# A change to a kernel

A Trainium2 kernel in Tile. Each change is traced through the code before it is run; then its result is given, and at the end why.

## The inputs

From the reference program:

~~~python
D_MODEL = 2048
BATCH = 1
SEQ = 256
DEPTH = 1
ATT_HEADS = 8
ATT_KV_HEADS = 2
HEAD_DIM = 128
IDX_HEADS = 8
IDX_DIM = 64
TOPK_MAX = 256
Q_BLOCK = 128
ROPE_THETA = 10000.0
ATT_SCALE = HEAD_DIM ** -0.5
IDX_SCALE = (IDX_HEADS * IDX_DIM) ** -0.5
HG_HEADS = 8
HG_KEY_DIM = 128
HG_VAL_DIM = 128
HG_CHUNK = 64
N_GROUPS = 4
EXPERTS_PER_GROUP = 8
N_EXPERTS = N_GROUPS * EXPERTS_PER_GROUP
EXPERT_FF = D_MODEL // 4
EPS = 1e-6
IN_SPLITS = (ATT_HEADS * HEAD_DIM, ATT_KV_HEADS * HEAD_DIM, ATT_KV_HEADS * HEAD_DIM,
             IDX_HEADS * IDX_DIM, IDX_DIM, IDX_HEADS,
             HG_HEADS * HG_KEY_DIM, HG_HEADS * HG_KEY_DIM, HG_HEADS * HG_VAL_DIM, HG_HEADS * HG_VAL_DIM,
             D_MODEL, D_MODEL)
IN_WIDTH = sum(IN_SPLITS)
kernel_name = 'hybrid_dsa_hgrn2_hmoe_block'
_first_inputs = setup_inputs
_narrow_inputs = setup_inputs
~~~

The reference program's inputs, by name, type and shape:

~~~text
x: float32 [1, 256, 2048]
c: float32 [1, 2048]
positions: int32 [1, 256]
w_ada: float32 [1, 2048, 12288]
b_ada: float32 [1, 12288]
g_norm1: float32 [1, 2048]
w_in: float32 [1, 2048, 10312]
g_head: float32 [1, 8, 128]
hg_lower_bounds: float32 [2, 1024]
w_attn_up: float32 [1, 1024, 2048]
w_hgrn_up: float32 [1, 1024, 2048]
w_out: float32 [1, 2048, 2048]
g_norm2: float32 [1, 2048]
w_router_group: float32 [1, 2048, 4]
b_router_group: float32 [1, 4]
w_router_expert: float32 [1, 2048, 32]
b_router_expert: float32 [1, 32]
w_exp_gate: float32 [1, 32, 2048, 512]
w_exp_up: float32 [1, 32, 2048, 512]
w_exp_down: float32 [1, 32, 512, 2048]
g_final: float32 [2048]
~~~

## The kernel

This version passes the check below. Parts that the changes do not touch are left out, as marked.

~~~python
from contextlib import ExitStack
import numpy as np
import concourse.bass as bass
from concourse import mybir
F32 = mybir.dt.float32
F32R = mybir.dt.float32r
I32 = mybir.dt.int32
AF = mybir.ActivationFunctionType
OP = mybir.AluOpType
AX = mybir.AxisListType
PSUM = bass.MemoryType.PSUM
D = 2048
S = 256
KT = D // 128
EPS = 1e-6
ATT_SCALE = 128 ** -0.5
IDX_SCALE = 512 ** -0.5
TOPK = 64
NEG = -1.0e30
LOWEST = -3.0e38
TAKEN = -3.3e38
C_HQ, C_HF, C_HI, C_HOG, C_GA, C_GH = 2120, 3144, 4168, 5192, 6216, 8264
N_EXP, CAP, FF = 32, 64, 512
R2 = 5
def _two_pi():
    parts, rest = [], 2 * np.pi
    for _ in range(2):
        m, e = np.frexp(rest)
        p = float(np.ldexp(np.floor(m * 4096), e - 12))
        parts.append(p)
        rest -= p
    return parts + [float(np.float32(rest))]
TWO_PI = _two_pi()
K_ID, K_IOTA, K_KEEP = 0, 128, 192
K_U, K_V, K_SU, K_NC, K_INV, K_CH, K_N = 192, 320, 448, 576, 704, 800, 802
# ... lines 36 to 38 left out
    same = (i[:, None] // 64) == (i[None, :] // 64)
# ... lines 40 to 44 left out
    for c0, dim in ((K_INV, 128), (K_INV + 64, 64)):
# ... lines 46 to 50 left out
class Block:
    def __init__(self, nc, tc, a, tap=None):
        self.nc, self.tc, self.a = nc, tc, a
        self.tap = tap or (lambda name, ap: None)
        with ExitStack() as ctx:
            self.ctx = ctx
            self.cst = ctx.enter_context(tc.tile_pool(name="cst", bufs=1))
            self.big = ctx.enter_context(tc.tile_pool(name="big", bufs=1))
            self.psum = ctx.enter_context(tc.tile_pool(name="ps", bufs=1, space=PSUM))
            self.n = 0
            self.sec = "a"
            with tc.tile_pool(name="dense", bufs=1, reuse_waits="tile") as self.dn:
# ... lines 63 to 69 left out
            with tc.tile_pool(name="moe", bufs=1, reuse_waits="tile") as self.moe:
                self.experts()
    def name(self, s):
        self.n += 1
        return f"{self.sec}_{s}{self.n}"
    def t8(self, shape, dt=F32):
        return self.big.tile(shape, dt, name=self.name("t8"), tag="t8", bufs=8)
    def t2(self, shape, dt=F32, tag="t2"):
        return self.dn.tile(shape, dt, name=self.name("t2"), tag=tag, bufs=25)
    def t1(self, shape, dt=F32):
        return self.dn.tile(shape, dt, name=self.name("t1"), tag="t1", bufs=6)
    def sm(self, shape, dt=F32):
        n = int(np.prod(shape[1:]))
        return self.dn.tile(shape, dt, name=self.name("sm"), tag="sm" if n <= 32 else "smm", bufs=48 if n <= 32 else 4)
    def keep(self, shape, dt=F32):
        return self.cst.tile(shape, dt, name=self.name("c"))
    def keepd(self, shape, dt=F32):
        return self.dn.tile(shape, dt, name=self.name("d"))
    def step(self, n=1):
        sec = self.sec
        for _ in range(n):
            while self.side:
                try:
                    next(self.side[0])
                    break
                except StopIteration:
                    self.side.pop(0)
        self.sec = sec
    def acc(self):
        return self.psum.tile([128, 512], F32, name=self.name("acc"), tag="acc", bufs=4)
    def misc(self):
        return self.psum.tile([128, 512], F32, name=self.name("ps"), tag="misc", bufs=3)
    def adabank(self):
        return self.psum.tile([128, 512], F32, name=self.name("ada"), tag="ada", bufs=1)
    def unit(self, src, shape):
        t = self.big.tile(shape, F32, name=self.name("u"), tag="ring", bufs=4)
        self.nc.sync.dma_start(t, src)
        return t
    def rsqrt(self, v, n):
        nc = self.nc
        sh = self.sm([128, 32], I32)
        nc.vector.tensor_scalar(sh[:, :n], v.bitcast(I32), 1, None, op0=OP.logical_shift_right)
        yi = self.sm([128, 32], I32)
        nc.vector.tensor_scalar(yi[:, :n], sh[:, :n], -1.0, float(0x5F3759DF), op0=OP.mult, op1=OP.add)
        y = yi.bitcast(F32)[:, :n]
        t = self.sm([128, 32])
        for _ in range(3):
            nc.vector.tensor_mul(t[:, :n], y, y)
            nc.vector.tensor_mul(t[:, :n], t[:, :n], v)
            nc.vector.tensor_scalar(t[:, :n], t[:, :n], -0.5, 1.5, op0=OP.mult, op1=OP.add)
            nc.vector.tensor_mul(y, y, t[:, :n])
        return y
    def mean_eps(self, ss, n):
        v = self.sm([128, 32])
        self.nc.vector.tensor_scalar(v[:, :ss.shape[-1]], ss, 1.0 / n, EPS, op0=OP.mult, op1=OP.add)
        return v[:, :ss.shape[-1]]
    def split_psum(self, ps, hi, lo, scale=1.0):
        nc = self.nc
        nc.scalar.activation(hi, ps, AF.Copy, scale=scale)
        if scale == 1.0:
            nc.vector.tensor_sub(lo, ps, hi.bitcast(F32))
        else:
            nc.vector.scalar_tensor_tensor(lo, ps, scale, hi.bitcast(F32), op0=OP.mult, op1=OP.subtract)
    def split_w(self, raw, n):
        nc = self.nc
        hi = self.dn.tile([128, 2, n], F32R, name=self.name("wr"), tag="wr", bufs=3)
        lo = self.dn.tile([128, 2, n], F32R, name=self.name("wl"), tag="wl", bufs=3)
        nc.scalar.activation(hi, raw, AF.Copy)
        nc.vector.tensor_sub(lo, raw, hi.bitcast(F32))
        return hi, lo
    def product(self, src, nk, c0, n, left, ps):
        nc = self.nc
        v = src.rearrange("(j p) c -> p j c", p=128)
        for u in range(nk // 4):
            raw = self.unit(v[:, 4 * u:4 * u + 4, c0:c0 + n], [128, 4, n])
            for q in range(2):
                hi, lo = self.split_w(raw[:, 2 * q:2 * q + 2, :], n)
                for jj in range(2):
                    j = 4 * u + 2 * q + jj
                    for t in range(2):
                        lr, ll = left(j, t)
                        self.three(ps[t][:, :n], lr, ll, hi[:, jj, :], lo[:, jj, :], j == 0, j == nk - 1)
            self.next_ada()
            self.step()
    def three(self, out, lr, ll, hi, lo, start, stop):
        mm = self.nc.tensor.matmul
        mm(out, lr, hi, start=start, stop=False)
        mm(out, lr, lo, start=False, stop=False)
        mm(out, ll, hi, start=False, stop=stop)
    def prepare(self):
# ... lines 160 to 164 left out
        crow = self.dn.tile([16, 128], F32, name="crow")
        nc.sync.dma_start(crow, a["c"].rearrange("o (r f) -> (o r) f", f=128))
        nc.sync.dma_start(k, a["consts"][:, 0:K_KEEP])
        rows = self.dn.tile([128, 128], F32, name="rows")
# ... lines 169 to 177 left out
        grow = self.dn.tile([16, 128], F32, name="grow")
        q.dma_start(grow, a["g_final"].rearrange("(r f) -> r f", f=128))
        self.k = k
        self.ident = k[:, K_ID:K_ID + 128]
        self.U, self.V, self.SU, self.NC = [kd[:, i - K_KEEP:i - K_KEEP + 128] for i in (K_U, K_V, K_SU, K_NC)]
# ... lines 183 to 190 left out
        ps = self.misc()
# ... lines 192 to 198 left out
        self.mod = {n: self.keep([128, 16]) for n in ("sc2", "sh2", "gt1", "gt2")}
# ... lines 200 to 205 left out
        ps = self.misc()
# ... lines 207 to 230 left out
        ps = self.misc()
        nc.tensor.transpose(ps[:, :16], grow, self.ident[:16, :16])
        self.gfin = self.keep([128, 16])
# ... lines 234 to 239 left out
        mx = self.t1([8, 128])
# ... lines 241 to 249 left out
        ps = self.misc()
# ... lines 251 to 254 left out
    def ada_turn(self, ps):
        nc = self.nc
        part = self.t2([128, 512])
        nc.scalar.activation(part, ps, AF.Copy)
        tp = self.misc()
        for i in range(4):
            nc.tensor.transpose(tp[:, i * 128:(i + 1) * 128], part[:, i * 128:(i + 1) * 128], self.ident)
        return tp.rearrange("p (i c r) -> p i c r", i=4, c=4)
# ... lines 263 to 279 left out
    def first_columns(self):
# ... lines 281 to 286 left out
        self.zi = [self.dn.tile([128, 584], F32, name=self.name("zi"), tag="zi", bufs=2) for _ in range(2)]
# ... lines 288 to 305 left out
        for g in range(4):
            ps = bank[g]
            v = self.ada_turn(ps)[:, :, :, 0]
            G = self.sm([128, 4, 2])
# ... lines 310 to 352 left out
    def left_h(self, j, t):
        s = slice(t * 128, (t + 1) * 128)
        return self.hr[j // 8][:, j % 8, s], self.hl[j // 8][:, j % 8, s]
    def rope_tables(self):
# ... lines 357 to 359 left out
        for t in range(2):
# ... lines 361 to 379 left out
            self.sin.append(sin)
    def rope(self, z, heads, half, t, c0):
        nc = self.nc
        n = heads * 2 * half
# ... lines 384 to 395 left out
    def attention(self):
# ... lines 397 to 470 left out
        self.yaT = [self.t8([128, 8, 256], F32R) for _ in range(2)]
        for t in range(2):
            nk = 128 * (t + 1)
            for g in range(2):
# ... lines 475 to 481 left out
                P = []
                for i2 in range(2):
# ... lines 484 to 490 left out
                    L = self.t2([128, 2, 256])
# ... lines 492 to 518 left out
        self.tap("yaT", self.yaT[0].bitcast(F32))
    def dense_columns(self, c0):
        ps = [self.acc(), self.acc()]
        self.product(self.a["w_in"][0], KT, c0, 512, self.left_h, ps)
        return ps
    def gate2(self, dst, ps, tmp):
        self.nc.scalar.activation(tmp, ps, AF.Tanh, scale=0.5)
        self.nc.vector.scalar_tensor_tensor(dst, tmp, 1.0, ps, op0=OP.add, op1=OP.mult)
    def middle_columns(self):
        self.sec = "hcol"
        nc, a = self.nc, self.a
        self.og = [[None] * 2 for _ in range(2)]
        self.f = [[None] * 2 for _ in range(2)]
        self.v = [[None] * 2 for _ in range(2)]
        for hh in range(2):
            AB = []
# ... lines 535 to 540 left out
            A, B = AB
# ... lines 542 to 571 left out
    def heads(self, x):
        return x.rearrange("p (h d) -> p h d", d=128)
    def hgrn(self):
# ... lines 575 to 583 left out
        self.yhT = [self.t8([128, 8, 256], F32R) for _ in range(2)]
        state = [None, None]
        late = []
        for hh in range(2):
            for t in range(2):
# ... lines 589 to 611 left out
                T = []
# ... lines 613 to 663 left out
        for t, hh, on, r in late:
# ... lines 665 to 677 left out
    def spread(self, col, ps):
        nc = self.nc
        dg = self.t2([128, 512])
        for i in range(4):
            nc.vector.tensor_scalar(dg[:, i * 128:(i + 1) * 128], self.ident, col[:, i:i + 1], None, op0=OP.mult)
        nc.tensor.matmul(ps, self.ones, dg, start=True, stop=True)
    def gates(self):
        self.sec = "gate"
        self.sig = [[None] * 8 for _ in range(2)]
        for c in range(8):
            ps = self.dense_columns(C_GA + 512 * c)
            for t in range(2):
                g = self.t2([128, 512])
                self.nc.scalar.activation(g, ps[t], AF.Tanh, scale=0.5)
                self.sig[t][c] = g
    def left_of(self, pair):
        def left(j, t):
            s = slice(t * 128, (t + 1) * 128)
            return pair[0][:, j, s], pair[1][:, j, s]
        return left
    def left_m(self, j, t):
        s = slice(t * 128, (t + 1) * 128)
        return self.mT[j // 8][0][:, j % 8, s], self.mT[j // 8][1][:, j % 8, s]
    def merge(self):
        self.sec = "up"
        nc, a = self.nc, self.a
        self.sec = "up"
        self.mT = [[self.t8([128, 8, 256], F32R) for _ in range(2)] for _ in range(2)]
        for c in range(4):
            pa = [self.acc(), self.acc()]
            self.product(a["w_attn_up"][0], 8, 512 * c, 512, self.left_of(self.yaT), pa)
            ph = [self.acc(), self.acc()]
            self.product(a["w_hgrn_up"][0], 8, 512 * c, 512, self.left_of(self.yhT), ph)
            for t in range(2):
                m, m2 = self.sig[t][c], self.sig[t][4 + c]
                nc.vector.scalar_tensor_tensor(m, m, 1.0, pa[t], op0=OP.add, op1=OP.mult)
                nc.vector.scalar_tensor_tensor(m2, m2, 1.0, ph[t], op0=OP.add, op1=OP.mult)
                nc.vector.tensor_add(m, m, m2)
                ps = self.misc()
                for i in range(4):
                    nc.tensor.transpose(ps[:, i * 128:(i + 1) * 128], m[:, i * 128:(i + 1) * 128], self.ident)
                s = slice(t * 128, (t + 1) * 128)
                g, j = c // 2, 4 * (c % 2)
                self.split_psum(self.heads(ps), self.mT[g][0][:, j:j + 4, s], self.mT[g][1][:, j:j + 4, s], scale=0.5)
    def router_weights(self):
        nc, a = self.nc, self.a
        q = nc.gpsimd
        wr = self.keepd([128, KT, 36])
        q.dma_start(wr[:, :, 0:4], a["w_router_group"][0].rearrange("(j p) e -> p j e", p=128))
        q.dma_start(wr[:, :, 4:36], a["w_router_expert"][0].rearrange("(j p) e -> p j e", p=128))
        br = self.keepd([128, 36])
        q.dma_start(br[:, 0:4], a["b_router_group"].to_broadcast([128, 4]))
        q.dma_start(br[:, 4:36], a["b_router_expert"].to_broadcast([128, 32]))
        self.wr, self.br = wr, br
    def router_bias(self):
        nc = self.nc
        sh2, G2 = self.mod["sh2"], self.mod["sc2"]
        nc.vector.tensor_mul(G2, G2, self.cols[:, 112:128])
        tr = self.sm([128, 36])
        nc.vector.tensor_scalar(tr, self.wr[:, 0, :], sh2[:, 0:1], None, op0=OP.mult)
        for j in range(1, KT):
            nc.vector.scalar_tensor_tensor(tr, self.wr[:, j, :], sh2[:, j:j + 1], tr, op0=OP.mult, op1=OP.add)
        ps = self.misc()
        nc.tensor.matmul(ps[:, 0:36], self.ones, tr, start=True, stop=True)
        nc.vector.tensor_add(self.br, self.br, ps[:, 0:36])
        nc.vector.tensor_mul(self.wr, self.wr, G2[:, :, None].to_broadcast([128, KT, 36]))
    def project(self):
# ... lines 745 to 747 left out
        self.x2 = [self.t8([128, D]) for _ in range(2)]
        ss = [self.sm([128, 4]) for _ in range(2)]
        rt = self.misc()
        for c in range(4):
            s = slice(512 * c, 512 * c + 512)
            gp = self.misc()
            self.spread(self.mod["gt1"][:, 4 * c:4 * c + 4], gp)
            gt = self.t2([128, 512])
            nc.scalar.activation(gt, gp, AF.Copy)
            ps = [self.acc(), self.acc()]
            self.product(a["w_out"][0], KT, 512 * c, 512, self.left_m, ps)
            for t in range(2):
                x = self.t2([128, 512])
                nc.gpsimd.dma_start(x, a["x"][0, t * 128:(t + 1) * 128, s])
                x2 = self.x2[t][:, s]
                nc.vector.tensor_mul(x2, ps[t], gt)
                nc.vector.tensor_add(x2, x2, x)
                scr = self.t2([128, 512])
                nc.scalar.activation(scr, x2, AF.Square, accum_out=ss[t][:, c:c + 1])
                tp = self.misc()
                for i in range(4):
                    nc.tensor.transpose(tp[:, i * 128:(i + 1) * 128], x2[:, i * 128:(i + 1) * 128], self.ident)
                xT = self.t2([128, 512])
                nc.vector.tensor_copy(xT, tp)
                for i in range(4):
                    nc.tensor.matmul(rt[:, 64 * t:64 * t + 36], xT[:, i * 128:(i + 1) * 128], self.wr[:, 4 * c + i, :],
                                     start=c == 0 and i == 0 and t == 0, stop=c == 3 and i == 3, skip_group_check=True)
        rstd = self.keep([128, 2])
        v = self.sm([128, 2])
        for t in range(2):
            nc.vector.tensor_reduce(v[:, t:t + 1], ss[t], axis=AX.X, op=OP.add)
        r = self.rsqrt(self.mean_eps(v, D), 2)
        nc.vector.tensor_copy(rstd, r)
        self.rstd = rstd
        self.route(rt)
    def route(self, rt):
        self.sec = "route"
        nc = self.nc
        T = lambda *s: self.sm([128, 2] + list(s))
        B = lambda x, *s: x.to_broadcast([128, 2] + list(s))
        V = nc.vector
        down = self.k[:, K_IOTA:K_IOTA + 8]
        lg = T(36)
        for t in range(2):
            V.scalar_tensor_tensor(lg[:, t, :], rt[:, 64 * t:64 * t + 36], self.rstd[:, t:t + 1], self.br, op0=OP.mult, op1=OP.add)
        self.tap("lg", lg)
        def first(values, n):
            mx = T(1)
            V.tensor_reduce(mx, values, axis=AX.X, op=OP.max)
            eq = T(n)
            V.tensor_tensor(eq, values, B(mx, n), op=OP.is_equal)
            w = T(n)
            V.tensor_scalar(w, down[:, None, 0:n].to_broadcast([128, 2, n]), -1.0, float(n), op0=OP.mult, op1=OP.add)
            V.tensor_mul(w, w, eq)
            m = T(1)
            V.tensor_reduce(m, w, axis=AX.X, op=OP.max)
            V.tensor_tensor(eq, w, B(m, n), op=OP.is_equal)
            return mx, eq
        g = lg[:, :, 0:4]
        gmax, og = first(g, 4)
        eg = T(4)
        V.tensor_sub(eg, g, B(gmax, 4))
        nc.scalar.activation(eg, eg, AF.Exp)
        pg = T(1)
        V.tensor_reduce(pg, eg, axis=AX.X, op=OP.add)
        e8 = T(8)
        tmp = T(8)
        for i in range(4):
            o = B(og[:, :, i:i + 1], 8)
            if i == 0:
                V.tensor_mul(e8, lg[:, :, 4:12], o)
            else:
                V.tensor_mul(tmp, lg[:, :, 4 + 8 * i:12 + 8 * i], o)
                V.tensor_add(e8, e8, tmp)
        m1, o1 = first(e8, 8)
        V.scalar_tensor_tensor(e8, o1, LOWEST, e8, op0=OP.mult, op1=OP.add)
        m2, o2 = first(e8, 8)
        ex = T(1)
        V.tensor_sub(ex, m2, m1)
        nc.scalar.activation(ex, ex, AF.Exp)
        den = T(1)
        V.tensor_scalar(den, ex, 1.0, None, op0=OP.add)
        V.tensor_mul(den, den, pg)
        V.reciprocal(den, den)
        w8 = T(8)
        V.tensor_mul(w8, o2, B(ex, 8))
        V.tensor_add(w8, w8, o1)
        V.tensor_mul(w8, w8, B(den, 8))
        V.tensor_add(o1, o1, o2)
        self.comb = self.keep([128, 2, 32])
        sel = self.keepd([128, 2, 32])
        for i in range(4):
            o = B(og[:, :, i:i + 1], 8)
            V.tensor_mul(sel[:, :, 8 * i:8 * i + 8], o1, o)
            V.tensor_mul(self.comb[:, :, 8 * i:8 * i + 8], w8, o)
        pos = self.misc()
        su = self.SU
        nc.tensor.matmul(pos[:, 0:32], su, sel[:, 0, :], start=True, stop=True)
        nc.tensor.matmul(pos[:, 32:64], su, sel[:, 1, :], start=False, stop=False, skip_group_check=True)
        nc.tensor.matmul(pos[:, 32:64], self.ones, sel[:, 0, :], start=False, stop=True, skip_group_check=True)
        self.pos = self.keep([128, 2, 32])
        V.scalar_tensor_tensor(self.pos, pos[:, 0:64].rearrange("p (t e) -> p t e", t=2), 1.0, sel, op0=OP.add, op1=OP.mult)
        V.tensor_scalar(self.pos, self.pos, -1.0, None, op0=OP.add)
        self.over = self.keep([128, 2, 32])
# ... lines 852 to 855 left out
        ps = self.misc()
        nc.tensor.matmul(ps[:, 0:1], self.ones, cnt, start=True, stop=True)
        self.flag = self.keep([128, 1], I32)
        V.tensor_copy(self.flag, ps[:, 0:1])
        self.tap("pos", self.pos)
        self.tap("comb", self.comb)
        for t in range(2):
            self.tap(f"x2{t}", self.x2[t])
    def slot(self, src, shape):
        tag, pool = self.ring_order[self.ring_i % len(self.ring_order)]
        self.ring_i += 1
        bufs = {"ring": 4, "t8": 8, "ring2": R2}[tag]
        t = pool.tile(shape, F32, name=self.name("u"), tag=tag, bufs=bufs)
        self.nc.sync.dma_start(t, src)
        return t
    def mt(self, shape, tag, bufs):
        return self.moe.tile(shape, F32, name=self.name(tag), tag=tag, bufs=bufs)
    def experts(self):
        self.sec = "moe"
        nc, a = self.nc, self.a
        V = nc.vector
        mm = nc.tensor.matmul
        self.ring_i = 0
        self.ring_order = [("ring", self.big)] * 4 + [("t8", self.big)] * 4 + [("ring2", self.moe)] * R2
        self.y = [self.t8([128, D]) for _ in range(2)]
        iota = self.k[:, K_IOTA:K_IOTA + CAP]
        wg = a["w_exp_gate"][0].rearrange("e (j p) f -> e p j f", p=128)
        wu = a["w_exp_up"][0].rearrange("e (j p) f -> e p j f", p=128)
        wd = a["w_exp_down"][0].rearrange("e (j p) d -> e p j d", p=128)
        for g4 in range(N_EXP // 4):
            P = []
            for t in range(2):
                p = self.mt([128, 4, CAP], "P", 4)
                for i in range(4):
                    e = 4 * g4 + i
                    V.tensor_scalar(p[:, i, :], iota, self.pos[:, t, e:e + 1], self.rstd[:, t:t + 1], op0=OP.is_equal, op1=OP.mult)
                P.append(p.rearrange("p e s -> p (e s)"))
            xg = self.gather(P)
            for pr in range(2):
                e0 = 4 * g4 + 2 * pr
                last = e0 == N_EXP - 2
                ps = self.misc()
                for t in range(2):
                    p = self.mt([128, 2, CAP], "Pc", 4)
                    for i in range(2):
                        V.tensor_scalar(p[:, i, :], iota, self.pos[:, t, e0 + i:e0 + i + 1], self.comb[:, t, e0 + i:e0 + i + 1],
                                        op0=OP.is_equal, op1=OP.mult)
                    nc.tensor.transpose(ps[:, t * 128:(t + 1) * 128], p.rearrange("p e s -> p (e s)"), self.ident)
                sc = self.mt([128, 256], "S", 3)
                V.tensor_copy(sc, ps[:, 0:256])
                gT = []
                for i in range(2):
                    e = e0 + i
                    sl = slice((2 * pr + i) * CAP, (2 * pr + i + 1) * CAP)
                    gu = self.acc()
                    for u in range(4):
                        wgu = [self.slot(w[e, :, 4 * u:4 * u + 4, :], [128, 4, FF]) for w in (wg, wu)]
                        for jj in range(4):
                            j = 4 * u + jj
                            for k in range(2):
                                mm(gu[64 * k:64 * k + 64, :], xg[j][:, sl], wgu[k][:, jj, :], start=j == 0, stop=j == KT - 1,
                                   skip_group_check=True)
                    gs = self.mt([128, FF], "gu", 2)
                    V.tensor_copy(gs, gu)
                    ps = self.misc()
                    for f in range(4):
                        nc.tensor.transpose(ps[:, f * 128:(f + 1) * 128], gs[:, f * 128:(f + 1) * 128], self.ident)
                    v = ps.rearrange("p (f s) -> p f s", f=4)
                    si = self.mt([128, 4, CAP], "si", 2)
                    nc.scalar.activation(si, v[:, :, 0:CAP], AF.Silu)
                    h = self.mt([128, 4, CAP], "hT", 4)
                    V.tensor_mul(h, si, v[:, :, CAP:2 * CAP])
                    gT.append(h)
                for c in range(4):
                    s = slice(512 * c, 512 * c + 512)
                    wdd = [self.slot(wd[e0 + i, :, :, s], [128, 4, 512]) for i in range(2)]
                    yp = self.acc()
                    for f in range(4):
                        for i in range(2):
                            mm(yp[64 * i:64 * i + 64, :], gT[i][:, f, :], wdd[i][:, f, :], start=f == 0, stop=f == 3,
                               skip_group_check=True)
                    ys = self.mt([128, 512], "ys", 3)
                    nc.scalar.activation(ys, yp, AF.Copy)
                    for t in range(2):
                        ps = self.misc()
                        mm(ps, sc[:, t * 128:(t + 1) * 128], ys, start=True, stop=True)
                        if e0 == 0:
                            V.tensor_copy(self.y[t][:, s], ps)
                        else:
                            V.tensor_add(self.y[t][:, s], self.y[t][:, s], ps)
        self.overflow(wg, wu, wd)
        for t in range(2):
            self.tap(f"y{t}", self.y[t])
        self.finish()
    def overflow(self, wg, wu, wd):
        nc, tc = self.nc, self.tc
        V = nc.vector
        mm = nc.tensor.matmul
        n = nc.values_load(self.flag[0:1, 0:1], min_val=0, max_val=2 * S)
        with tc.If(n > 0):
            P = []
            for t in range(2):
                p = self.mt([128, 2, 128], "P", 4)
                V.memset(p, 0.0)
                V.tensor_scalar(p[:, t, :], self.ident, self.rstd[:, t:t + 1], None, op0=OP.mult)
                P.append(p.rearrange("p e s -> p (e s)"))
            xg = self.gather(P)
            with tc.For_i(0, N_EXP, 1) as e:
                pg = [self.acc(), self.acc()]
                pu = [self.acc(), self.acc()]
                one = bass.ds(e, 1)
                for u in range(4):
                    wgu = [self.slot(w[one, :, 4 * u:4 * u + 4, :].rearrange("o p j f -> p (o j) f"), [128, 4, FF]) for w in (wg, wu)]
                    for jj in range(4):
                        j = 4 * u + jj
                        for t in range(2):
                            for k, ps in ((0, pg), (1, pu)):
                                mm(ps[t], xg[j][:, t * 128:(t + 1) * 128], wgu[k][:, jj, :], start=j == 0, stop=j == KT - 1)
                hT = []
                for t in range(2):
                    h = self.mt([128, FF], "ys", 3)
                    nc.scalar.activation(h, pg[t], AF.Silu)
                    V.tensor_mul(h, h, pu[t])
                    ps = self.misc()
                    for f in range(4):
                        nc.tensor.transpose(ps[:, f * 128:(f + 1) * 128], h[:, f * 128:(f + 1) * 128], self.ident)
                    x = self.mt([128, FF], "gu", 2)
                    V.tensor_copy(x, ps)
                    hT.append(x)
                for c in range(4):
                    s = slice(512 * c, 512 * c + 512)
                    w = self.slot(wd[one, :, :, s].rearrange("o p j d -> p (o j) d"), [128, 4, 512])
                    for t in range(2):
                        ps = self.misc()
                        for f in range(4):
                            mm(ps, hT[t][:, f * 128:(f + 1) * 128], w[:, f, :], start=f == 0, stop=f == 3)
                        y = self.y[t][:, s]
                        V.scalar_tensor_tensor(y, ps, self.over[:, t, one], y, op0=OP.mult, op1=OP.add)
    def gather(self, P):
        nc = self.nc
        xg = []
        for j in range(KT):
            ps = self.misc()
            for t in range(2):
                nc.tensor.matmul(ps[:, 0:256], self.x2[t][:, j * 128:(j + 1) * 128], P[t], start=t == 0, stop=t == 1)
            x = self.mt([128, 256], "xg", 22)
            nc.scalar.activation(x, ps[:, 0:256], AF.Identity, scale=self.mod["sc2"][:, j:j + 1], bias=self.mod["sh2"][:, j:j + 1])
            xg.append(x)
        return xg
    def rows_of(self, col):
        dg = self.mt([128, 512], "ys", 3)
        for i in range(4):
            self.nc.vector.tensor_scalar(dg[:, i * 128:(i + 1) * 128], self.ident, col[:, i:i + 1], None, op0=OP.mult)
        ps = self.acc()
        self.nc.tensor.matmul(ps, self.ones, dg, start=True, stop=True)
        return ps
    def finish(self):
        self.sec = "fin"
        nc, a = self.nc, self.a
        V = nc.vector
        ss = [self.mt([128, 4], "ss", 2) for _ in range(2)]
        for c in range(4):
            s = slice(512 * c, 512 * c + 512)
            gp = self.rows_of(self.mod["gt2"][:, 4 * c:4 * c + 4])
            for t in range(2):
                y = self.y[t][:, s]
                V.tensor_mul(y, y, gp)
                V.tensor_add(y, y, self.x2[t][:, s])
                scr = self.mt([128, 512], "ys", 3)
                nc.scalar.activation(scr, y, AF.Square, accum_out=ss[t][:, c:c + 1])
        v = self.mt([128, 2], "s2", 2)
        for t in range(2):
            V.tensor_reduce(v[:, t:t + 1], ss[t], axis=AX.X, op=OP.add)
        self.sm = lambda shape, dt=F32: self.moe.tile(shape, dt, name=self.name("sm"), tag="sm", bufs=8)
        r = self.rsqrt(self.mean_eps(v, D), 2)
        for c in range(4):
            s = slice(512 * c, 512 * c + 512)
            gp = self.rows_of(self.gfin[:, 4 * c:4 * c + 4])
            for t in range(2):
                y = self.y[t][:, s]
                V.scalar_tensor_tensor(y, y, r[:, t:t + 1], gp, op0=OP.mult, op1=OP.mult)
                nc.scalar.dma_start(a["out"][0, t * 128:(t + 1) * 128, s], y)
def body(nc, tc, a, tap=None):
    Block(nc, tc, a, tap)
_INS = ["x", "c", "positions", "w_ada", "b_ada", "g_norm1", "w_in", "g_head", "hg_lower_bounds", "w_attn_up", "w_hgrn_up",
        "w_out", "g_norm2", "w_router_group", "b_router_group", "w_router_expert", "b_router_expert",
        "w_exp_gate", "w_exp_up", "w_exp_down", "g_final"]
def kernel(**inputs):
# ... lines 1044 to 1049 left out
    a = {n: nc.dram_tensor(n, v.shape, mybir.dt.from_np(v.dtype), kind="ExternalInput").ap() for n, v in arrays.items()}
    a["out"] = nc.dram_tensor("out", (1, S, D), F32, kind="ExternalOutput").ap()
# ... lines 1052 to 1056 left out
~~~

## The check

Each version is built for the chip and then run in the instruction-level simulator with its race detector on. The run must end, and the outputs must be finite and agree with the reference within bounds. A version can fail by a data race, a semaphore race, a deadlock, NaN or inf, wrong values, a read of memory that it has not written, or a refusal by the build. The simulator fills memory that was never written with NaN and refuses most reads of bytes that still belong to an earlier tile. Tile gives a tile its slot at its first write; tiles of one tag take their slots in the order in which the code first writes them, while other ready work may be reordered; a deadlock over slots is found when the kernel is built.

## Change 1, to the kernel above

~~~diff
--- before.py
+++ after.py
@@ -21,7 +21,7 @@
 TAKEN = -3.3e38
 C_HQ, C_HF, C_HI, C_HOG, C_GA, C_GH = 2120, 3144, 4168, 5192, 6216, 8264
 N_EXP, CAP, FF = 32, 64, 512
-R2 = 5
+R2 = 6
 def _two_pi():
     parts, rest = [], 2 * np.pi
     for _ in range(2):
@@ -80,7 +80,7 @@
         return self.dn.tile(shape, dt, name=self.name("t1"), tag="t1", bufs=6)
     def sm(self, shape, dt=F32):
         n = int(np.prod(shape[1:]))
-        return self.dn.tile(shape, dt, name=self.name("sm"), tag="sm" if n <= 32 else "smm", bufs=48 if n <= 32 else 4)
+        return self.dn.tile(shape, dt, name=self.name("sm"), tag="sm" if n <= 32 else "smm", bufs=40 if n <= 32 else 8)
     def keep(self, shape, dt=F32):
         return self.cst.tile(shape, dt, name=self.name("c"))
     def keepd(self, shape, dt=F32):
@@ -114,8 +114,13 @@
         y = yi.bitcast(F32)[:, :n]
         t = self.sm([128, 32])
         for _ in range(3):
-            nc.vector.tensor_mul(t[:, :n], y, y)
-            nc.vector.tensor_mul(t[:, :n], t[:, :n], v)
+            if n <= 2:
+                for i in range(n):
+                    nc.vector.scalar_tensor_tensor(t[:, i:i + 1], y[:, i:i + 1], v[:, i:i + 1], y[:, i:i + 1],
+                                                   op0=OP.mult, op1=OP.mult)
+            else:
+                nc.vector.tensor_mul(t[:, :n], y, y)
+                nc.vector.tensor_mul(t[:, :n], t[:, :n], v)
             nc.vector.tensor_scalar(t[:, :n], t[:, :n], -0.5, 1.5, op0=OP.mult, op1=OP.add)
             nc.vector.tensor_mul(y, y, t[:, :n])
         return y
@@ -704,15 +709,15 @@
         self.sec = "up"
         self.mT = [[self.t8([128, 8, 256], F32R) for _ in range(2)] for _ in range(2)]
         for c in range(4):
-            pa = [self.acc(), self.acc()]
-            self.product(a["w_attn_up"][0], 8, 512 * c, 512, self.left_of(self.yaT), pa)
-            ph = [self.acc(), self.acc()]
-            self.product(a["w_hgrn_up"][0], 8, 512 * c, 512, self.left_of(self.yhT), ph)
-            for t in range(2):
-                m, m2 = self.sig[t][c], self.sig[t][4 + c]
-                nc.vector.scalar_tensor_tensor(m, m, 1.0, pa[t], op0=OP.add, op1=OP.mult)
-                nc.vector.scalar_tensor_tensor(m2, m2, 1.0, ph[t], op0=OP.add, op1=OP.mult)
-                nc.vector.tensor_add(m, m, m2)
+            for k, (w, left) in enumerate((("w_attn_up", self.yaT), ("w_hgrn_up", self.yhT))):
+                ps = [self.acc(), self.acc()]
+                self.product(a[w][0], 8, 512 * c, 512, self.left_of(left), ps)
+                for t in range(2):
+                    m = self.sig[t][4 * k + c]
+                    nc.vector.scalar_tensor_tensor(m, m, 1.0, ps[t], op0=OP.add, op1=OP.mult)
+            for t in range(2):
+                m = self.sig[t][c]
+                nc.vector.tensor_add(m, m, self.sig[t][4 + c])
                 ps = self.misc()
                 for i in range(4):
                     nc.tensor.transpose(ps[:, i * 128:(i + 1) * 128], m[:, i * 128:(i + 1) * 128], self.ident)
@@ -729,6 +734,8 @@
         q.dma_start(br[:, 0:4], a["b_router_group"].to_broadcast([128, 4]))
         q.dma_start(br[:, 4:36], a["b_router_expert"].to_broadcast([128, 32]))
         self.wr, self.br = wr, br
+        self.rev = self.keepd([128, 8])
+        nc.vector.tensor_scalar(self.rev, self.k[:, K_IOTA:K_IOTA + 8], -1.0, 8.0, op0=OP.mult, op1=OP.add)
     def router_bias(self):
         nc = self.nc
         sh2, G2 = self.mod["sh2"], self.mod["sc2"]
@@ -756,19 +763,24 @@
             nc.scalar.activation(gt, gp, AF.Copy)
             ps = [self.acc(), self.acc()]
             self.product(a["w_out"][0], KT, 512 * c, 512, self.left_m, ps)
+            x2 = []
             for t in range(2):
                 x = self.t2([128, 512])
                 nc.gpsimd.dma_start(x, a["x"][0, t * 128:(t + 1) * 128, s])
-                x2 = self.x2[t][:, s]
-                nc.vector.tensor_mul(x2, ps[t], gt)
-                nc.vector.tensor_add(x2, x2, x)
+                x2.append(self.x2[t][:, s])
+                nc.vector.tensor_mul(x2[t], ps[t], gt)
+                nc.vector.tensor_add(x2[t], x2[t], x)
                 scr = self.t2([128, 512])
-                nc.scalar.activation(scr, x2, AF.Square, accum_out=ss[t][:, c:c + 1])
+                nc.scalar.activation(scr, x2[t], AF.Square, accum_out=ss[t][:, c:c + 1])
+            for t in range(2):
                 tp = self.misc()
                 for i in range(4):
-                    nc.tensor.transpose(tp[:, i * 128:(i + 1) * 128], x2[:, i * 128:(i + 1) * 128], self.ident)
+                    nc.tensor.transpose(tp[:, i * 128:(i + 1) * 128], x2[t][:, i * 128:(i + 1) * 128], self.ident)
                 xT = self.t2([128, 512])
-                nc.vector.tensor_copy(xT, tp)
+                if t:
+                    nc.vector.tensor_copy(xT, tp)
+                else:
+                    nc.scalar.activation(xT, tp, AF.Copy)
                 for i in range(4):
                     nc.tensor.matmul(rt[:, 64 * t:64 * t + 36], xT[:, i * 128:(i + 1) * 128], self.wr[:, 4 * c + i, :],
                                      start=c == 0 and i == 0 and t == 0, stop=c == 3 and i == 3, skip_group_check=True)
@@ -783,63 +795,52 @@
     def route(self, rt):
         self.sec = "route"
         nc = self.nc
-        T = lambda *s: self.sm([128, 2] + list(s))
-        B = lambda x, *s: x.to_broadcast([128, 2] + list(s))
         V = nc.vector
-        down = self.k[:, K_IOTA:K_IOTA + 8]
-        lg = T(36)
-        for t in range(2):
-            V.scalar_tensor_tensor(lg[:, t, :], rt[:, 64 * t:64 * t + 36], self.rstd[:, t:t + 1], self.br, op0=OP.mult, op1=OP.add)
-        self.tap("lg", lg)
-        def first(values, n):
-            mx = T(1)
-            V.tensor_reduce(mx, values, axis=AX.X, op=OP.max)
-            eq = T(n)
-            V.tensor_tensor(eq, values, B(mx, n), op=OP.is_equal)
-            w = T(n)
-            V.tensor_scalar(w, down[:, None, 0:n].to_broadcast([128, 2, n]), -1.0, float(n), op0=OP.mult, op1=OP.add)
-            V.tensor_mul(w, w, eq)
-            m = T(1)
-            V.tensor_reduce(m, w, axis=AX.X, op=OP.max)
-            V.tensor_tensor(eq, w, B(m, n), op=OP.is_equal)
+        T = lambda n, m: self.sm([128, n, m])
+        g, e = T(2, 4), T(8, 8)
+        for t in range(2):
+            for out, c0, n in ((e[:, 4 * t:4 * t + 4, :].rearrange("p g e -> p (g e)"), 4, 32), (g[:, t, :], 0, 4)):
+                V.scalar_tensor_tensor(out, rt[:, 64 * t + c0:64 * t + c0 + n], self.rstd[:, t:t + 1], self.br[:, c0:c0 + n],
+                                       op0=OP.mult, op1=OP.add)
+        self.tap("g", g)
+        self.tap("e", e)
+        def first(v, r, n):
+            mx, eq, m = T(r, 1), T(r, n), T(r, 1)
+            V.tensor_reduce(mx, v, axis=AX.X, op=OP.max)
+            V.tensor_tensor(eq, v, mx.to_broadcast([128, r, n]), op=OP.is_equal)
+            V.tensor_mul(eq, eq, self.rev[:, None, 0:n].to_broadcast([128, r, n]))
+            V.tensor_reduce(m, eq, axis=AX.X, op=OP.max)
+            V.tensor_tensor(eq, eq, m.to_broadcast([128, r, n]), op=OP.is_equal)
             return mx, eq
-        g = lg[:, :, 0:4]
-        gmax, og = first(g, 4)
-        eg = T(4)
-        V.tensor_sub(eg, g, B(gmax, 4))
+        m1, o1 = first(e, 8, 8)
+        gmax, og = first(g, 2, 4)
+        e2 = T(8, 8)
+        V.scalar_tensor_tensor(e2, o1, LOWEST, e, op0=OP.mult, op1=OP.add)
+        eg = T(2, 4)
+        V.tensor_sub(eg, g, gmax.to_broadcast([128, 2, 4]))
         nc.scalar.activation(eg, eg, AF.Exp)
-        pg = T(1)
+        m2, o2 = first(e2, 8, 8)
+        pg = T(2, 1)
         V.tensor_reduce(pg, eg, axis=AX.X, op=OP.add)
-        e8 = T(8)
-        tmp = T(8)
-        for i in range(4):
-            o = B(og[:, :, i:i + 1], 8)
-            if i == 0:
-                V.tensor_mul(e8, lg[:, :, 4:12], o)
-            else:
-                V.tensor_mul(tmp, lg[:, :, 4 + 8 * i:12 + 8 * i], o)
-                V.tensor_add(e8, e8, tmp)
-        m1, o1 = first(e8, 8)
-        V.scalar_tensor_tensor(e8, o1, LOWEST, e8, op0=OP.mult, op1=OP.add)
-        m2, o2 = first(e8, 8)
-        ex = T(1)
+        sel = self.keepd([128, 2, 32])
+        self.comb = self.keep([128, 2, 32])
+        sel8 = sel.rearrange("p t (g e) -> p (t g) e", e=8)
+        comb8 = self.comb.rearrange("p t (g e) -> p (t g) e", e=8)
+        og1 = og.rearrange("p t g -> p (t g)")[:, :, None].to_broadcast([128, 8, 8])
+        V.tensor_add(sel8, o1, o2)
+        V.tensor_mul(sel8, sel8, og1)
+        ex = T(8, 1)
         V.tensor_sub(ex, m2, m1)
         nc.scalar.activation(ex, ex, AF.Exp)
-        den = T(1)
+        den = T(8, 1)
         V.tensor_scalar(den, ex, 1.0, None, op0=OP.add)
-        V.tensor_mul(den, den, pg)
+        d24 = den.rearrange("p (t g) o -> p t (g o)", t=2)
+        V.tensor_mul(d24, d24, pg.to_broadcast([128, 2, 4]))
         V.reciprocal(den, den)
-        w8 = T(8)
-        V.tensor_mul(w8, o2, B(ex, 8))
-        V.tensor_add(w8, w8, o1)
-        V.tensor_mul(w8, w8, B(den, 8))
-        V.tensor_add(o1, o1, o2)
-        self.comb = self.keep([128, 2, 32])
-        sel = self.keepd([128, 2, 32])
-        for i in range(4):
-            o = B(og[:, :, i:i + 1], 8)
-            V.tensor_mul(sel[:, :, 8 * i:8 * i + 8], o1, o)
-            V.tensor_mul(self.comb[:, :, 8 * i:8 * i + 8], w8, o)
+        V.tensor_mul(d24, d24, og)
+        V.tensor_mul(comb8, o2, ex.to_broadcast([128, 8, 8]))
+        V.tensor_add(comb8, comb8, o1)
+        V.tensor_mul(comb8, comb8, den.to_broadcast([128, 8, 8]))
         pos = self.misc()
         su = self.SU
         nc.tensor.matmul(pos[:, 0:32], su, sel[:, 0, :], start=True, stop=True)
@@ -877,7 +878,11 @@
         mm = nc.tensor.matmul
         self.ring_i = 0
         self.ring_order = [("ring", self.big)] * 4 + [("t8", self.big)] * 4 + [("ring2", self.moe)] * R2
-        self.y = [self.t8([128, D]) for _ in range(2)]
+        self.z = [self.t8([128, D]) for _ in range(2)]
+        gt2 = self.moe.tile([128, D], F32, name="gt2")
+        for c in range(4):
+            ps = self.rows_of(self.mod["gt2"][:, 4 * c:4 * c + 4])
+            V.tensor_copy(gt2[:, 512 * c:512 * c + 512], ps)
         iota = self.k[:, K_IOTA:K_IOTA + CAP]
         wg = a["w_exp_gate"][0].rearrange("e (j p) f -> e p j f", p=128)
         wu = a["w_exp_up"][0].rearrange("e (j p) f -> e p j f", p=128)
@@ -890,19 +895,11 @@
                     e = 4 * g4 + i
                     V.tensor_scalar(p[:, i, :], iota, self.pos[:, t, e:e + 1], self.rstd[:, t:t + 1], op0=OP.is_equal, op1=OP.mult)
                 P.append(p.rearrange("p e s -> p (e s)"))
-            xg = self.gather(P)
+            xg = []
+            if g4:
+                self.gather(P, xg, KT)
             for pr in range(2):
                 e0 = 4 * g4 + 2 * pr
-                last = e0 == N_EXP - 2
-                ps = self.misc()
-                for t in range(2):
-                    p = self.mt([128, 2, CAP], "Pc", 4)
-                    for i in range(2):
-                        V.tensor_scalar(p[:, i, :], iota, self.pos[:, t, e0 + i:e0 + i + 1], self.comb[:, t, e0 + i:e0 + i + 1],
-                                        op0=OP.is_equal, op1=OP.mult)
-                    nc.tensor.transpose(ps[:, t * 128:(t + 1) * 128], p.rearrange("p e s -> p (e s)"), self.ident)
-                sc = self.mt([128, 256], "S", 3)
-                V.tensor_copy(sc, ps[:, 0:256])
                 gT = []
                 for i in range(2):
                     e = e0 + i
@@ -910,6 +907,7 @@
                     gu = self.acc()
                     for u in range(4):
                         wgu = [self.slot(w[e, :, 4 * u:4 * u + 4, :], [128, 4, FF]) for w in (wg, wu)]
+                        self.gather(P, xg, 4 * u + 4)
                         for jj in range(4):
                             j = 4 * u + jj
                             for k in range(2):
@@ -926,6 +924,17 @@
                     h = self.mt([128, 4, CAP], "hT", 4)
                     V.tensor_mul(h, si, v[:, :, CAP:2 * CAP])
                     gT.append(h)
+                ps = self.misc()
+                for t in range(2):
+                    p = self.mt([128, 2, CAP], "Pc", 4)
+                    for i in range(2):
+                        V.tensor_scalar(p[:, i, :], iota, self.pos[:, t, e0 + i:e0 + i + 1], self.comb[:, t, e0 + i:e0 + i + 1],
+                                        op0=OP.is_equal, op1=OP.mult)
+                    nc.tensor.transpose(ps[:, t * 128:(t + 1) * 128], p.rearrange("p e s -> p (e s)"), self.ident)
+                sc = self.mt([128, 256], "S", 2)
+                nc.scalar.activation(sc, ps[:, 0:256], AF.Copy)
+                if e0 == N_EXP - 2:
+                    self.prepare_finish()
                 for c in range(4):
                     s = slice(512 * c, 512 * c + 512)
                     wdd = [self.slot(wd[e0 + i, :, :, s], [128, 4, 512]) for i in range(2)]
@@ -934,20 +943,19 @@
                         for i in range(2):
                             mm(yp[64 * i:64 * i + 64, :], gT[i][:, f, :], wdd[i][:, f, :], start=f == 0, stop=f == 3,
                                skip_group_check=True)
-                    ys = self.mt([128, 512], "ys", 3)
-                    nc.scalar.activation(ys, yp, AF.Copy)
+                    ys = self.mt([128, 512], "ys", 4)
+                    V.tensor_mul(ys, yp, gt2[:, s])
                     for t in range(2):
                         ps = self.misc()
                         mm(ps, sc[:, t * 128:(t + 1) * 128], ys, start=True, stop=True)
-                        if e0 == 0:
-                            V.tensor_copy(self.y[t][:, s], ps)
-                        else:
-                            V.tensor_add(self.y[t][:, s], self.y[t][:, s], ps)
-        self.overflow(wg, wu, wd)
-        for t in range(2):
-            self.tap(f"y{t}", self.y[t])
+                        V.tensor_add(self.z[t][:, s], (self.x2 if e0 == 0 else self.z)[t][:, s], ps)
+                    if e0 == N_EXP - 2:
+                        self.scale_columns(c)
+        self.overflow(wg, wu, wd, gt2)
+        for t in range(2):
+            self.tap(f"z{t}", self.z[t])
         self.finish()
-    def overflow(self, wg, wu, wd):
+    def overflow(self, wg, wu, wd, gt2):
         nc, tc = self.nc, self.tc
         V = nc.vector
         mm = nc.tensor.matmul
@@ -959,7 +967,7 @@
                 V.memset(p, 0.0)
                 V.tensor_scalar(p[:, t, :], self.ident, self.rstd[:, t:t + 1], None, op0=OP.mult)
                 P.append(p.rearrange("p e s -> p (e s)"))
-            xg = self.gather(P)
+            xg = self.gather(P, [], KT)
             with tc.For_i(0, N_EXP, 1) as e:
                 pg = [self.acc(), self.acc()]
                 pu = [self.acc(), self.acc()]
@@ -973,7 +981,7 @@
                                 mm(ps[t], xg[j][:, t * 128:(t + 1) * 128], wgu[k][:, jj, :], start=j == 0, stop=j == KT - 1)
                 hT = []
                 for t in range(2):
-                    h = self.mt([128, FF], "ys", 3)
+                    h = self.mt([128, FF], "ys", 4)
                     nc.scalar.activation(h, pg[t], AF.Silu)
                     V.tensor_mul(h, h, pu[t])
                     ps = self.misc()
@@ -989,12 +997,16 @@
                         ps = self.misc()
                         for f in range(4):
                             mm(ps, hT[t][:, f * 128:(f + 1) * 128], w[:, f, :], start=f == 0, stop=f == 3)
-                        y = self.y[t][:, s]
-                        V.scalar_tensor_tensor(y, ps, self.over[:, t, one], y, op0=OP.mult, op1=OP.add)
-    def gather(self, P):
-        nc = self.nc
-        xg = []
-        for j in range(KT):
+                        y = self.mt([128, 512], "ys", 4)
+                        V.tensor_mul(y, ps, gt2[:, s])
+                        z = self.z[t][:, s]
+                        V.scalar_tensor_tensor(z, y, self.over[:, t, one], z, op0=OP.mult, op1=OP.add)
+            for c in range(4):
+                self.scale_columns(c)
+    def gather(self, P, xg, upto):
+        nc = self.nc
+        while len(xg) < upto:
+            j = len(xg)
             ps = self.misc()
             for t in range(2):
                 nc.tensor.matmul(ps[:, 0:256], self.x2[t][:, j * 128:(j + 1) * 128], P[t], start=t == 0, stop=t == 1)
@@ -1003,38 +1015,47 @@
             xg.append(x)
         return xg
     def rows_of(self, col):
-        dg = self.mt([128, 512], "ys", 3)
+        dg = self.mt([128, 512], "ys", 4)
         for i in range(4):
             self.nc.vector.tensor_scalar(dg[:, i * 128:(i + 1) * 128], self.ident, col[:, i:i + 1], None, op0=OP.mult)
         ps = self.acc()
         self.nc.tensor.matmul(ps, self.ones, dg, start=True, stop=True)
         return ps
+    def prepare_finish(self):
+        nc = self.nc
+        self.zg = [self.t8([128, D]) for _ in range(2)]
+        self.ss = [self.mt([128, 4], "ss", 2) for _ in range(2)]
+        self.gf = []
+        for c in range(4):
+            ps = self.rows_of(self.gfin[:, 4 * c:4 * c + 4])
+            for i in range(2):
+                x = self.mt([128, 256], "xg", 22)
+                nc.scalar.activation(x, ps[:, 256 * i:256 * i + 256], AF.Copy)
+                self.gf.append(x)
+    def scale_columns(self, c):
+        nc = self.nc
+        for t in range(2):
+            z = self.z[t][:, 512 * c:512 * c + 512]
+            scr = self.mt([128, 512], "ys", 4)
+            nc.scalar.activation(scr, z, AF.Square, accum_out=self.ss[t][:, c:c + 1])
+            for i in range(2):
+                s = slice(512 * c + 256 * i, 512 * c + 256 * i + 256)
+                nc.vector.tensor_mul(self.zg[t][:, s], self.z[t][:, s], self.gf[2 * c + i])
     def finish(self):
         self.sec = "fin"
         nc, a = self.nc, self.a
         V = nc.vector
-        ss = [self.mt([128, 4], "ss", 2) for _ in range(2)]
-        for c in range(4):
-            s = slice(512 * c, 512 * c + 512)
-            gp = self.rows_of(self.mod["gt2"][:, 4 * c:4 * c + 4])
-            for t in range(2):
-                y = self.y[t][:, s]
-                V.tensor_mul(y, y, gp)
-                V.tensor_add(y, y, self.x2[t][:, s])
-                scr = self.mt([128, 512], "ys", 3)
-                nc.scalar.activation(scr, y, AF.Square, accum_out=ss[t][:, c:c + 1])
         v = self.mt([128, 2], "s2", 2)
         for t in range(2):
-            V.tensor_reduce(v[:, t:t + 1], ss[t], axis=AX.X, op=OP.add)
+            V.tensor_reduce(v[:, t:t + 1], self.ss[t], axis=AX.X, op=OP.add)
         self.sm = lambda shape, dt=F32: self.moe.tile(shape, dt, name=self.name("sm"), tag="sm", bufs=8)
         r = self.rsqrt(self.mean_eps(v, D), 2)
         for c in range(4):
             s = slice(512 * c, 512 * c + 512)
-            gp = self.rows_of(self.gfin[:, 4 * c:4 * c + 4])
-            for t in range(2):
-                y = self.y[t][:, s]
-                V.scalar_tensor_tensor(y, y, r[:, t:t + 1], gp, op0=OP.mult, op1=OP.mult)
-                nc.scalar.dma_start(a["out"][0, t * 128:(t + 1) * 128, s], y)
+            nc.scalar.activation(self.zg[0][:, s], self.zg[0][:, s], AF.Copy, scale=r[:, 0:1])
+            V.tensor_scalar(self.zg[1][:, s], self.zg[1][:, s], r[:, 1:2], None, op0=OP.mult)
+            for t in range(2):
+                nc.sync.dma_start(a["out"][0, t * 128:(t + 1) * 128, s], self.zg[t][:, s])
 def body(nc, tc, a, tap=None):
     Block(nc, tc, a, tap)
 _INS = ["x", "c", "positions", "w_ada", "b_ada", "g_norm1", "w_in", "g_head", "hg_lower_bounds", "w_attn_up", "w_hgrn_up",
~~~

### Trace

1. Hunks in order.
- `R2 = 6`: tag "ring2" gets 6 slots; `ring_order` has 14 entries.
- `sm`: tag "sm" 48→40 slots, "smm" 4→8.
- `rsqrt`: for n ≤ 2, one `scalar_tensor_tensor` per column.
- `merge`: loop over k; same "acc" tiles, same `sig` indices.
- `router_weights`: new `self.rev` [128, 8] from `k[:, K_IOTA:K_IOTA + 8]`.
- `project`: t loop split in two; `xT` copy for t = 0 on ScalarE; tags "misc", "t2".
- `route`: rewritten on [128, 8, 8] tiles; tags "sm", "smm".
- `experts`: `y`→`z` ("t8"), new `gt2` [128, 2048] in moe, staged `gather`, `sc` block moved ("S" 3→2), "ys" 3→4, calls to `prepare_finish`, `scale_columns`.
- `overflow`: `gt2` factor, `scale_columns` after the loop.
- `gather(P, xg, upto)`; `rows_of` "ys" 4.
- `prepare_finish`: `zg` (2 × "t8"), `ss`, `gf` (8 × "xg").
- `finish`: scales `zg`, stores on the sync queue.

2. `rsqrt`, n = 2: t = (y·v)·y per column, equal to y²v. `v[:, i:i + 1]` is a [128, 1] fp32 scalar in SBUF, legal on VectorE.

3. `merge`: k = 0 touches `sig[t][c]` with the attention product, k = 1 touches `sig[t][4 + c]` with the hgrn product; the add follows both. Four "acc" tiles per c as before, with earlier reads.

4. `rev` = 8 − iota = 8, 7, …, 1. For n = 4 the weights are 8..5, positive and descending, so the first maximum wins. Its source `k` is loaded in `prepare`. The call of `router_weights` in `__init__` is left out.

5. `project`: "misc" has 3 slots, `rt` holds one through the loop. `gp` is released after `activation(gt, gp, ...)`; `tp` for t = 0 and t = 1 then use the two others, each released by its copy. Both reads of PSUM are on VectorE or ScalarE. Start flags on `rt` are unchanged.

6. `route`, slots. "smm" takes tiles with more than 32 elements: `e`, `eq` (o1), `e2`, `eq` (o2) = 4 tiles of 64 floats, against 8 slots. "sm": g, mx/m three times, og, eg, pg, ex, den, `cnt` = 13, plus a handful from `project`; 40 is ample here. Use of "sm" in attention and hgrn is left out.
Values: `e[:, 4t + g, :]` holds logits of group g; top two are found per row. `sel8 = (o1 + o2)·og1`. `den = og / ((1 + ex)·pg)`, `comb8 = (o2·ex + o1)·den`: the old formula on the chosen group, zero elsewhere. ex ≤ 1 and pg ≥ 1, so nothing overflows. `e2 = o1·LOWEST + e` stays finite in fp32.

7. Staged gather, g4 = 0: pr 0, i 0 fills `xg` to 4, 8, 12, 16 before j = 4u..4u+3 is read; later calls find `len(xg) == 16`. For g4 ≥ 1 all 16 come first. "xg" count stays 16 per group.

8. Arithmetic of z: e0 = 0 writes `z = x2 + sc^T(yp·gt2)`, later pairs add. `gt2` rows are identical across partitions (ones × diagonal), so the column factor commutes with the scatter. `gt2` is fully written by four copies before its first read.

9. moe space per partition: ring2 +8 KiB, gt2 +8 KiB, ys +2 KiB, S −1 KiB, so +17 KiB. New total: ring2 48, gt2 8, P 4, Pc 2, S 2, gu 4, si 2, hT 4, ys 8, xg 22, small about 1.5: about 106 KiB. big holds 8×8 + 4×8 = 96 KiB. Sum 202 KiB plus cst (`k` 768 B, `pos`, `comb`, `over` 768 B, mod and gfin 320 B, the rest left out). The Trainium skill, SBUF — State Buffer, gives about 208 KiB usable. In the earlier phase the dense pool held t2 50, wr/wl 24, t1 at least 3, zi 4.6 KiB and more beside the same 96. The total cannot be formed exactly; the margin is a few KiB and stays a risk of refusal.

10. "t8" slots (8): `x2` 2, `z` 2, four for weight ring tiles, as with `y` before. From e0 = 30 `zg` takes 2 more, first written in `scale_columns(0)`. Six are long-lived, 2 remain for the ring. Question: does any step need more than 2 "t8" ring tiles live? `wdd` and `wgu` come in pairs, each pair read by matmuls before the next pair is required. In the main path at most 2 are needed; it closes. `zg[0]`'s first write waits only for a ring tile whose matmuls precede it.

11. "t8" inside `tc.If`: `x2`, `z`, `zg` are all used there, 2 slots free. The `For_i` body takes 12 consecutive ring tiles, pairs then singles, each released by its matmuls. Two slots suffice: `ring_i` is 384 at the loop and 384 mod 14 = 6, so only two of the 12 come under "t8".

12. "xg" slots (22), main path at e0 = 30. The 16 tiles of g4 = 7 are last read by the gu matmuls of i = 1, which stand before `prepare_finish()`. The 8 `gf` tiles take 6 free slots and 2 released ones. No cycle yet.

13. "xg" slots inside `overflow`. `self.gf[0..7]` are read by `scale_columns(c)` at the end of the If body, after the `For_i` loop, so all 8 stay live from `prepare_finish` to that point. `xg = self.gather(P, [], KT)` writes 16 more tiles of tag "xg", and every trip e = 0..31 reads `xg[j]` for j = 0..15, so all 16 are live through the loop. Demand: 8 + 16 = 24; `bufs` is 22 in both `gather` and `prepare_finish`. Run by hand: j = 0..13 take the 14 free slots. The first write of j = 14, `activation(x, ps[:, 0:256], AF.Identity, ...)`, needs a release. Candidates: `xg[0..13]`, released only after the loop, which needs `xg[14]` at u = 3, jj = 2; `gf[2c + i]`, released after `tensor_mul(self.zg..., self.z..., self.gf...)`, which reads `z` written in the loop body by `scalar_tensor_tensor(z, y, self.over..., z)`, itself downstream of `pg`/`pu` that need j = 14, 15. Every release depends on the write that waits for it. The If body is scheduled at build whatever `flag` holds, so the cycle does not depend on the inputs. The old code had only 16 live tiles here.

14. Remaining places. "ys" (4): in the loop `h`, `y`, `scr` are each released by their next reader. `ss[t][:, c]` is written by `accum_out` in the main path and again in the If; whether a second `accum_out` overwrites is not decided by printed lines, and matters only if the branch runs. `finish`: `activation(..., AF.Copy, scale=r[:, 0:1])` uses a pointer scale with Copy; the Trainium skill, ScalarE activation tables, says Copy gets special operand handling without stating a ban, so refusal is possible but not shown. The stores cover t = 0, 1 and c = 0..3.

15. Weighing. The slot cycle of step 13 is certain on every schedule: 24 live tiles against 22 slots. Space (step 9) and the Copy scale (step 14) are possible refusals that might be met earlier, but neither is established. Forecast: the build finds a deadlock over "xg" slots in `overflow`.

Verdict before the run: it deadlocks (chance of passing: 10 in 100).

### Result

The version deadlocked.

~~~text
DeadlockException: Deadlock detected!
Tile moe_xg2503_10870 (needed by I-10871, InstActivation from kernel.py::1014) is waiting for a slot of tag 'xg' of pool 'moe' (bufs=22); all of that tag's slots are held by moe_xg2426_10623, moe_xg2427_10625, moe_xg2430_10634, moe_xg2431_10636, moe_xg2434_10645, moe_xg2435_10647, moe_xg2438_10656, moe_xg2439_10658, moe_xg2475_10800, moe_xg2477_10805, moe_xg2479_10810, moe_xg2481_10815, moe_xg2483_10820, moe_xg2485_10825, moe_xg2487_10830, moe_xg2489_10835, moe_xg2491_10840, moe_xg2493_10845, moe_xg2495_10850, moe_xg2497_10855, moe_xg2499_10860, moe_xg2501_10865.
If the tiles on a line above must be live at the same time, raise bufs= for their tag or give some of them another tag.
  line 1073, in kernel: with tile.TileContext(nc) as tc:
~~~

## Trying a fix

Step 13 found this. The holders of 'xg' are its eight `gf` tiles (moe_xg2426 to moe_xg2439) and `xg[0..13]` (moe_xg2475 to moe_xg2501); moe_xg2503, `xg[14]`, waits. Rebuilding `gf` after the loop ends that overlap without spending step 9's scarce space on more slots.

~~~diff
--- before.py
+++ after.py
@@ -1002,4 +1002,5 @@
                         z = self.z[t][:, s]
                         V.scalar_tensor_tensor(z, y, self.over[:, t, one], z, op0=OP.mult, op1=OP.add)
+            self.gain_rows()
             for c in range(4):
                 self.scale_columns(c)
@@ -1026,4 +1027,7 @@
         self.zg = [self.t8([128, D]) for _ in range(2)]
         self.ss = [self.mt([128, 4], "ss", 2) for _ in range(2)]
+        self.gain_rows()
+    def gain_rows(self):
+        nc = self.nc
         self.gf = []
         for c in range(4):
~~~

The first `gf` set is last read before the If, so its slots serve `gather`. After the loop the 16 gathered tiles are dead, and eight new tiles fit in 22 slots. `rows_of` adds only short-lived "ys" and "acc" tiles, whose loop users have ended, and no SBUF is added. The "t8" slots in the loop and the Copy scale remain the risks, since the deadlock could have hidden a later refusal. Chance of passing: 80 in 100.

The patched version passed the check.

The pass confirms that 22 "xg" slots now suffice and that the build refuses neither the space nor the Copy scale; it does not show that the overflow branch executed, and the patched version was not run on a chip. The patch cures the fault. It gives up reuse of the prepared `gf` in that branch, which builds the same rows again after its loop; the preparation in the main path stays.

## Why change 1 failed

The rule comes from the message: tiles of one tag that are live together must fit in that tag's `bufs`, here 22 for "xg". Before the change `gather` filled the same 22 slots with 16 tiles, and no "xg" tile from outside the branch was read after its loop, so six slots stood free.

On a chip. The build stops while the instructions are being ordered, so no program exists and nothing reaches a chip.

The trace in hindsight. Step 13 decided it: 24 tiles against 22 slots, stalled at j = 14. One detail of step 14 is false: `scr` is written in `scale_columns`, outside the `For_i` loop, and has no reader, so no next reader releases it. This does not touch the verdict.

The patched version adds no pool space and keeps the `AF.Copy` with `scale=r[:, 0:1]`, so the refusal doubts of steps 9 and 14 are settled for the build. It keeps the second `accum_out` into `ss`; whether the branch executed is not shown, so that doubt stays open. The loop of step 11 still loads through "t8", and the build found no deadlock there. Steps 4, 6 and 9 rested partly on left-out lines (the call of `router_weights`, other "sm" use, pool contents).

To carry over. When a change puts long-lived tiles under a tag that another routine also uses, find their last read, including reads at the end of a `tc.If` body, and add every other tile of that tag that must be live at one time before that read, such as those a loop in between keeps live. Compare the sum with `bufs`.
